# A change to a kernel

A Trainium2 kernel in Tile for eight cores. Each change is traced through the code before it is run; then its result is given, and at the end why.

## The inputs

From the reference program:

~~~python
D_MODEL = 1024
BATCH = 1
SEQ = 512
DEPTH = 2
GRID_W = 64
NA_WIN_ROWS = 8
NA_WIN_COLS = 16
NA_HEADS = 16
NA_HEAD_DIM = D_MODEL // NA_HEADS
MLA_HEADS = 16
MLA_Q_RANK = 384
MLA_KV_RANK = 256
MLA_NOPE = 64
MLA_ROPE = 32
MLA_V = 64
ROPE_BASE = 10000.0
Q_BLOCK = 128
PLE_DIM = 256
EPS = 1e-6
N_MIXERS = 2
N_A = (DEPTH + 1) // 2
N_B = DEPTH // 2
kernel_name = "hybrid_natten_mla_encoder"
_drawn_inputs = setup_float32
def setup_float32(seed: int = 0) -> dict:
    key = jax.random.key(0)
    ks = jax.random.split(key, 20)
    f32 = jnp.float32
    def w(k, shape, fan_in):
        return jax.random.normal(k, shape, f32) * fan_in ** -0.5
    def gain(k, shape):
        return 1.0 + 0.05 * jax.random.normal(k, shape, f32)
    na_in = 4 * NA_HEADS * NA_HEAD_DIM
    mla_in = MLA_Q_RANK + MLA_KV_RANK + MLA_ROPE + MLA_HEADS * MLA_V
    return {
        "x": jax.random.normal(ks[0], (BATCH, SEQ, D_MODEL), f32),
        "p": jax.random.normal(ks[1], (DEPTH, BATCH, SEQ, PLE_DIM), f32),
        "norm_g": gain(ks[2], (DEPTH, D_MODEL)),
        "na_w_in": w(ks[3], (N_A, D_MODEL, na_in), D_MODEL),
        "na_rpb": 0.1 * jax.random.normal(ks[4], (N_A, NA_HEADS, 2 * NA_WIN_ROWS - 1, 2 * NA_WIN_COLS - 1), f32),
        "na_w_out": w(ks[5], (N_A, NA_HEADS * NA_HEAD_DIM, D_MODEL), NA_HEADS * NA_HEAD_DIM),
        "mla_w_in": w(ks[6], (N_B, D_MODEL, mla_in), D_MODEL),
        "mla_q_norm": gain(ks[7], (N_B, MLA_Q_RANK)),
        "mla_w_qb": w(ks[8], (N_B, MLA_Q_RANK, MLA_HEADS * (MLA_NOPE + MLA_ROPE)), MLA_Q_RANK),
        "mla_kv_norm": gain(ks[9], (N_B, MLA_KV_RANK)),
        "mla_w_kvb": w(ks[10], (N_B, MLA_KV_RANK, MLA_HEADS * (MLA_NOPE + MLA_V)), MLA_KV_RANK),
        "mla_w_out": w(ks[11], (N_B, MLA_HEADS * MLA_V, D_MODEL), MLA_HEADS * MLA_V),
        "ple_norm": gain(ks[12], (DEPTH, D_MODEL)),
        "ple_w_gate": w(ks[13], (DEPTH, D_MODEL, D_MODEL), D_MODEL),
        "ple_w_proj": w(ks[14], (DEPTH, PLE_DIM, D_MODEL), PLE_DIM),
        "final_norm": gain(ks[15], (D_MODEL,)),
    }
def setup_float32(seed=0):
    import zlib
    import numpy as np
    out = dict(_drawn_inputs(seed))
    spreads = {}
    factors = {'norm_g': 6.554, 'na_rpb': 8.0, 'mla_q_norm': 8.0, 'mla_kv_norm': 8.0, 'ple_norm': 99.981}
    for name, (base, spread) in spreads.items():
        noise = np.random.default_rng([zlib.crc32(name.encode()), seed]).standard_normal(out[name].shape)
        drawn = base * np.exp(spread * noise) if base else spread * noise
        out[name] = __import__('jax').numpy.asarray(drawn.astype(out[name].dtype))
    for name, factor in factors.items():
        out[name] = (out[name] * factor).astype(out[name].dtype)
    return out
def setup_inputs():
    return {k: jnp.asarray(v).astype(jnp.bfloat16) for k, v in setup_float32(0).items()}
~~~

## The kernel

This version passes the check below. Parts that the changes do not touch are left out, as marked.

~~~python
import numpy as np
from concourse.replica_groups import get_cc_xor_peer_info
from concourse import mybir
import concourse.bass as bass
BF = mybir.dt.bfloat16
F32 = mybir.dt.float32
F16 = mybir.dt.float16
F32R = mybir.dt.float32r
A = mybir.AluOpType
ACTF = mybir.ActivationFunctionType
AX = mybir.AxisListType
ET = mybir.EngineType
GROUPS = [list(range(8))]
EPS = 1e-6
SC = 96.0 ** -0.5
def input_shard_spec():
    c8 = ("core_a", "core_b", "hbm")
    return {
        "p": (None, None, c8, None),
        "na_rpb": (None, c8, None, None),
        "mla_w_qb": (None, None, c8),
        "mla_w_kvb": (None, None, c8),
    }
ALIAS = {
    "xall": "xT", "wo1": "wr", "wg1": "xw",
    "h1": "h0", "hp1": "hp", "th1": "gs", "t3": "t1", "x2": "hpg",
    "sz1": "zs", "z1t": "zth", "ph1": "rB", "ob": "th", "hg1": "hg",
    "q1_0": "qz0", "q1_1": "qz1", "k1_0": "kTp", "k1_1": "zf", "v1": "vTp", "go": "gz",
    "oall": "wcl", "kraw0": "dlo", "kraw1": "dhi", "D": "BM", "pj1": "wk4",
}
def _tables():
    import ml_dtypes
    bf = ml_dtypes.bfloat16
    ident = np.eye(128, dtype=np.float32)
    rev = ident[::-1].copy()
    mask = np.zeros((128, 3, 32), np.float32)
    for ti, b in enumerate((0, 1, 3)):
        for pr in range(128):
            col = 16 * b + 15 - pr % 16
            st = min(max(col - 8, 0), 48)
            for cc in range(32):
                kc = 16 * b - 8 + cc
                if not (st <= kc < st + 16):
                    mask[pr, ti, cc] = -1e9
    pos = np.arange(512, dtype=np.float32)
    inv = (1.0 / (10000.0 ** (np.arange(0, 32, 2, dtype=np.float32) / 32))).astype(np.float32)
    ang = pos[:, None] * inv[None, :]
    c, s = np.cos(ang).T, np.sin(ang).T
    cs = np.concatenate([c, c, -s, s], 0)
    cs = (np.concatenate([cs, cs], 0) / 16).astype(np.float16)
    bfc = np.concatenate([ident, rev, mask.reshape(128, 96)], 1).astype(bf)
    c32 = np.concatenate([c, c], 0)
    s32 = np.concatenate([-s, s], 0)
    csk = np.stack([np.tile(c32, (4, 1)), np.tile(s32, (4, 1))], 1).astype(np.float32)
    return bfc, cs, csk
def kernel(tc, ins, outs):
# ... lines 57 to 61 left out
    out = outs[0]
    sync, act, dve, pool, pe = nc.sync, nc.scalar, nc.vector, nc.gpsimd, nc.tensor
    def after(inst, dep):
        tc.add_manual_dep(inst.ins, dep.ins.name,
                          mybir.DependencyInfo(mybir.DependencyClass.Sync, mybir.DependencyReason.DATA), reason="gate")
    with tc.sbuf_pool(name="sb", bufs=1) as P, tc.psum_pool(name="ps", bufs=1) as PS, \
            tc.manual_schedule(engines={ET.PE, ET.DVE, ET.Activation, ET.Pool, ET.SP}):
        def T(shape, dt, name, bufs=1):
            return P.tile(shape, dt, name=name, tag=ALIAS.get(name, name), bufs=bufs)
        def ptile(tag, bufs):
            return lambda shape, name, dt=F32: PS.tile(shape, dt, name=name, tag=tag, bufs=bufs)
        mmps, tpps, sps, smps = ptile("mm", 2), ptile("tp", 2), ptile("s", 2), ptile("sm", 2)
        wz = T([128, 512], BF, "warm")
        dve.memset(wz[:], 0.0)
        one1 = T([1, 1], F32, "one1")
        dve.memset(one1[:], 1.0)
        rpT = T([128, 2, 249], BF, "rpT")
        dve.memset(rpT[:], 0.0)
        epst = T([128, 1], F32, "epst")
        dve.memset(epst[:], EPS)
        dum = T([1, 1], F32, "dum")
        mh = T([128, 1], F32, "mh")
        dve.memset(mh[:], -0.5)
        def table(func):
            act.activation(dum[:], one1[:], func)
        table(ACTF.Sqrt)
        def warm(n, ps=None, cols=512):
            if ps is None:
                ps = smps([128, 512], "fill")
            for _ in range(n):
                pe.matmul(ps[:, 0:cols], lhsT=wz[:, 0:128], rhs=wz[:, 0:cols], start=True, stop=True)
        x = ins["x"][0]
        bfc = T([128, 352], BF, "bfc")
        xw = T([128, 8192], BF, "xw")
        xt = [xw[:, 1024 * t:1024 * t + 1024] for t in range(4)]
        wb = [xw[:, 4096 + 1024 * j:5120 + 1024 * j].rearrange("p (k n) -> p k n", k=8) for j in range(4)]
        grow = T([37, 128], BF, "grow")
        sync.dma_start(out=xt[0], in_=x[0:128, :])
        sync.dma_start(out=bfc[:], in_=bfc_d[:, :])
        sync.dma_start(out=grow[0:16, :], in_=ins["norm_g"].rearrange("i (k p) -> (i k) p", p=128))
        for t in range(1, 4):
            sync.dma_start(out=xt[t], in_=x[128 * t:128 * t + 128, :])
        pid = sync.partition_id()
        w_in = ins["na_w_in"][0].rearrange("(k p) n -> p k n", p=128)
        rpb = ins["na_rpb"]
        def window(h, a, n, b, m, lo, hi):
            sync.dma_start(out=rpT[16 * a + b:16 * (a + n - 1) + b + m, h, lo:hi],
                           in_=bass.AP(rpb, 465 * h - 8 + 31 * a + b + lo, [[31, n], [1, m], [1, hi - lo]]))
        for j in range(4):
            for s in range(2):
                sync.dma_start(out=wb[j][:, 4 * s:4 * s + 4, :],
                               in_=w_in[:, 4 * s:4 * s + 4, bass.ds(pid * 128 + 1024 * j, 128)])
            if j == 1:
                window(0, 1, 7, 0, 16, 0, 249)
                window(1, 0, 7, 0, 16, 0, 249)
                window(0, 0, 1, 0, 8, 8, 249)
                window(0, 0, 1, 8, 8, 0, 249)
                window(1, 7, 1, 0, 8, 0, 249)
                window(1, 7, 1, 8, 8, 0, 241)
        xo = T([64, 1024], BF, "xo")
        sync.dma_start(out=xo[:], in_=x[bass.ds(pid * 64, 64), :])
        po = T([64, 2, 256], BF, "po")
        sync.dma_start(out=po[:], in_=ins["p"][:, 0].rearrange("i t c -> t i c"))
        sync.dma_start(out=grow[16:32, :], in_=ins["ple_norm"].rearrange("i (k p) -> (i k) p", p=128))
        sync.dma_start(out=grow[32:35, :], in_=ins["mla_q_norm"][0].rearrange("(k p) -> k p", p=128))
        sync.dma_start(out=grow[35:37, :], in_=ins["mla_kv_norm"][0].rearrange("(k p) -> k p", p=128))
        def loadw(src, kt, n, name, split, gate=None):
            t = T([128, kt, n], BF, name)
            v = src.rearrange("(k p) n -> p k n", p=128)
            st = kt // split
            for s in range(split):
                i = sync.dma_start(out=t[:, s * st:(s + 1) * st, :], in_=v[:, s * st:(s + 1) * st, :])
                if gate is not None and s == 0:
                    after(i, gate)
            return t
        w1v = ins["mla_w_in"][0].rearrange("(k p) n -> p k n", p=128)
        pj0 = loadw(ins["ple_w_proj"][0], 2, 1024, "pj0", 2)
        wkr = T([128, 8, 32], BF, "wkr")
        sync.dma_start(out=wkr[:], in_=w1v[:, :, 640:672])
        wo0 = loadw(ins["na_w_out"][0], 8, 1024, "wo0", 8)
        wg0 = T([128, 8, 1024], BF, "wg0")
        wg0v = ins["ple_w_gate"][0].rearrange("(k p) n -> p k n", p=128)
        NG = 4
        for s in range(NG):
            sync.dma_start(out=wg0[:, s, :], in_=wg0v[:, s, :])
        idb, rev = bfc[:, 0:128], bfc[:, 128:256]
        maskc = bfc[:, 256:352].rearrange("p (t c) -> p t c", t=3)
        warm(5)
        gps = smps([128, 16], "gps", BF)
        pe.transpose(gps[:], grow[0:16, :], idb[0:16, 0:16])
        gT0 = T([128, 16], F32, "gT0")
        dve.tensor_copy(gT0[:], gps[:])
        zf = T([128, 640], F32, "zf")
        qz = [T([128, 512], F32R, f"qz{h}") for h in range(2)]
# ... lines 156 to 158 left out
        ones16 = T([128, 128], F16, "ones16")
        idf = T([128, 128], F32, "idf")
        onesf = T([128, 128], F32, "onesf")
        onesr = T([128, 128], F32R, "onesr")
        pool.memset(zf[:], 0.0)
        pool.memset(ones16[:], 1.0)
        pool.memset(onesf[:], 1.0)
        pool.tensor_copy(qz[0][64:128, :], zf[64:128, 0:512])
        pool.tensor_copy(qz[1][0:64, :], zf[0:64, 0:512])
        pool.tensor_copy(kTp[:].rearrange("p a b -> p (a b)"), zf[:])
        pool.memset(vTp[:], 0.0)
        pool.tensor_copy(onesr[:], onesf[:])
        pool.tensor_copy(id16[:], idb)
        pool.tensor_copy(idf[:], idb)
        ss = T([128, 4], F32, "ss")
        xT = T([128, 8, 512], F32R, "xT")
        wra = T([128, 4, 8, 128], F32R, "wr")
        wr = [wra[:, j] for j in range(4)]
        qp = mmps([128, 512], "qp")
        for t in range(4):
            jk = T([128, 1024], BF, "junk", bufs=2)
            act.activation(jk[:], xt[t], ACTF.Square, accum_out=ss[:, t:t + 1])
            tp = tpps([128, 8, 128], f"xtp{t}", BF)
            for k in range(8):
                pe.transpose(tp[:, k, :], xt[t][:, 128 * k:128 * k + 128], idb)
            if t in (1, 2):
                warm(2, qp)
            for lo, hi in (((0, 4), (4, 8)) if t == 0 else ((0, 8),)):
                dve.tensor_tensor(xT[:, lo:hi, 128 * t:128 * t + 128], tp[:, lo:hi],
                                  gT0[:, lo:hi].unsqueeze(2).broadcast_to([128, hi - lo, 128]), A.mult)
        rt = T([128, 4], F32, "rt")
        act.activation(rt[:], ss[:], ACTF.Sqrt, scale=1.0 / 1024, bias=epst[:])
        table(ACTF.Exp)
        rstd = T([128, 4], F32, "rstd")
        dve.reciprocal(rstd[:], rt[:])
        rhi = T([128, 4], F32R, "rhi")
        rlo = T([128, 4], F32, "rlo")
        dve.tensor_copy(rhi[:], rstd[:])
        dve.tensor_tensor(rlo[:], rstd[:], rhi[:], A.subtract)
        dhi = T([128, 4, 128], F32R, "dhi")
        dlo = T([128, 4, 128], F32R, "dlo")
        BM = T([128, 3, 2, 2, 8, 16], BF, "BM")
        for j in (0, 1):
            for k4 in range(4):
                pool.tensor_copy(wr[j][:, 2 * k4:2 * k4 + 2, :], wb[j][:, 2 * k4:2 * k4 + 2, :])
        CL = 0.125
        NP = ((0, 64), (64, 0))
        rB = T([128, 512], F32, "rB")
        r3d = rB[:].rearrange("p (r c) -> p r c", r=8)
        gT = T([128, 37], F32, "gT")
        gTc = T([128, 5], F32, "gTc")
        xoT = T([128, 8, 64], F16, "xoT")
        pT = T([128, 2, 2, 64], BF, "pT")
        pleB0 = T([128, 8, 64], F16, "pleB0")
        g1B = T([128, 8, 64], F16, "g1B")
        pleB1 = T([128, 8, 64], F16, "pleB1")
        wk4 = T([128, 8, 2, 128], BF, "wk4")
        pair = T([128, 64], F32, "pair")
        csx = T([128, 2, 512], F16, "csx")
        selz = T([128, 2, 128], F32, "selz")
        selb = T([128, 2, 128], F32R, "selb")
        vt = T([128, 5, 128], F16, "vt")
        zs = T([128, 512], F32, "zs")
        zth = T([128, 512], F32, "zth")
        sz = T([128, 512], F32, "sz")
        gz = T([128, 512], F16, "gz")
        o0 = T([128, 8, 64], F16, "o0")
        ccA = tc.collective(replica_groups=GROUPS, shared_outs=[o0[:]], sems=1)
        cA = ccA.__enter__()
        N = {n: [None] * 4 for n in ("S", "nm", "Pm", "rs", "ri", "di", "tp", "PT", "OT")}
        X = {}
        def proj(ps, j, ks=range(8), lo=0, hi=512):
            for k in ks:
                pe.matmul(ps[:, lo:hi], lhsT=wr[j][:, k, :], rhs=xT[:, k, lo:hi], start=(k == 0), stop=(k == 7))
        proj(qp, 0, lo=0, hi=256)
        proj(qp, 0, lo=256, hi=512)
        kp = mmps([128, 512], "kp")
        def n_dhi():
            dve.tensor_tensor(dhi[:], idf[:].unsqueeze(1).broadcast_to([128, 4, 128]),
                              rhi[:].unsqueeze(2).broadcast_to([128, 4, 128]), A.mult)
            for t in range(2):
                act.mul(dlo[:, t, :], idf[:], rlo[:, t:t + 1])
            dve.tensor_tensor(dlo[:, 2:4], idf[:].unsqueeze(1).broadcast_to([128, 2, 128]),
                              rlo[:, 2:4].unsqueeze(2).broadcast_to([128, 2, 128]), A.mult)
        def n_ka():
            proj(kp, 1, range(5, 8))
        def n_kb():
            proj(kp, 1, range(0, 5))
        def n_rBmm():
            X["rBp"] = smps([128, 512], "rBp")
            for e, d in enumerate((dhi, dlo)):
                pe.matmul(X["rBp"][:], lhsT=onesr[:], rhs=d[:].rearrange("p t c -> p (t c)"), start=(e == 0), stop=(e == 1))
        def n_rB():
            act.copy(rB[:], X["rBp"][:])
        def n_qz(h):
            sl = slice(64 * h, 64 * h + 64)
            dve.tensor_tensor(qz[h][sl].rearrange("p (b r c) -> p b r c", b=4, r=8),
                              qp[sl, :].rearrange("p (r b c) -> p b r c", r=8, b=4),
                              rB[sl, :].rearrange("p (r b c) -> p b r c", r=8, b=4), A.mult)
        def n_kT():
            dve.scalar_tensor_tensor(kTp[:, :, 8:72], kp[:].rearrange("p (r c) -> p r c", r=8), 0.125, r3d, A.mult, A.mult)
        def castw(j, i, eng):
            if eng == "ACT":
                act.copy(wr[j][:, 4 * i:4 * i + 4, :], wb[j][:, 4 * i:4 * i + 4, :])
            else:
                for k in (2 * i, 2 * i + 1):
                    pool.tensor_copy(wr[j][:, 2 * k:2 * k + 2, :], wb[j][:, 2 * k:2 * k + 2, :])
        def n_w2(i):
            castw(2, i, "ACT")
        def n_w3(i):
            castw(3, i, "ACT")
        def n_gp():
            X["gp"] = smps([128, 37], "gps2", BF)
            pe.transpose(X["gp"][:], grow[:], idb[0:37, 0:37])
        def n_gT():
            dve.tensor_copy(gT[:], X["gp"][:])
        def n_gTc():
            dve.tensor_scalar(gTc[:], gT[:, 32:37], CL, None, A.mult)
        def n_xo():
            X["xo"] = tpps([128, 8, 64], "xop", BF)
            for k in range(8):
                pe.transpose(X["xo"][:, k, :], xo[:, 128 * k:128 * k + 128], idb[0:64, 0:64])
        def n_xoT():
            act.copy(xoT[:], X["xo"][:])
        def n_pt():
            X["pt"] = tpps([128, 2, 2, 64], "ptp", BF)
            for i in range(2):
                for k in range(2):
                    pe.transpose(X["pt"][:, i, k, :], po[:, i, 128 * k:128 * k + 128], idb[0:64, 0:64])
        def n_pT():
            dve.tensor_scalar(pT[:], X["pt"][:], 0.5, None, A.mult)
        def n_B(th):
            ty, h = divmod(th, 10)
            base = rpT[:, h, :]
            for hf in range(2):
                tv = bass.AP(base.tensor, base.offset + 16 * hf, [list(base.ap[0]), [31, 8], [1, 16]])
                pool.tensor_tensor(BM[:, ty, h, hf], tv,
                                   maskc[:, ty, 16 * hf:16 * hf + 16].unsqueeze(1).broadcast_to([128, 8, 16]), A.add)
        def gain(t, c0):
            pool.tensor_copy(t[:], gT[:, c0:c0 + 8].unsqueeze(2).broadcast_to([128, 8, 64]))
        def n_pb0():
            gain(pleB0, 16)
        def n_g1B():
            gain(g1B, 8)
        def n_pb1():
            gain(pleB1, 24)
        def rope_cols(o, n, sc):
            wk4v = wk4[:].rearrange("p k m (e c) -> p k m e c", e=4)
            pool.tensor_copy(wk4v[:, :, o // 128, :, o % 128:o % 128 + n],
                             wkr[:, :, sc:sc + n].unsqueeze(2).broadcast_to([128, 8, 4, n]))
        def n_wk4a():
            rope_cols(0, 32, 0)
        def n_wk4b():
            rope_cols(128, 16, 16)
        def n_wk4c():
            rope_cols(144, 16, 0)
        def n_pair():
            pool.tensor_tensor(pair[:], idf[:, 0:64], idf[:, 64:128], A.add)
        def n_csx():
            pool.memset(csx[0:64, 0, :], 1.0 / 16)
            pool.memset(csx[64:128, 1, :], 1.0 / 16)
        def n_sel():
            pool.memset(selz[:], 0.0)
            for h in range(2):
                n0, p0 = NP[h]
                pool.memset(selz[0:64, h, n0:n0 + 64], 1.0)
                pool.memset(selz[64:128, h, p0:p0 + 64], 1.0)
            pool.tensor_copy(selb[:], selz[:])
        def n_S(b):
            S = N["S"][b] = (sps if b < 2 else smps)([128, 2, 256], f"S{b}")
            for h in range(2):
                pe.matmul(S[:, h, :], lhsT=rev, rhs=BM[:, (0, 1, 1, 2)[b], h].rearrange("p a b c -> p (a b c)"), start=True, stop=False)
                pe.matmul(S[:, h, :], lhsT=qz[h][:, 128 * b:128 * b + 128],
                          rhs=kTp[:, :, 16 * b:16 * b + 32].rearrange("p r (f c) -> p f r c", f=2), start=False, stop=True)
        def n_m(b):
            N["nm"][b] = T([128, 2], F32, "nm", bufs=4)
            dve.tensor_reduce(N["nm"][b][:], N["S"][b][:], AX.X, A.max, negate=True)
        def n_e(b):
            N["Pm"][b] = T([128, 2, 256], F16, "Pm", bufs=3)
            N["rs"][b] = T([128, 2], F32, "rs", bufs=4)
            for h in range(2):
                act.activation(N["Pm"][b][:, h, :], N["S"][b][:, h, :], ACTF.Exp, bias=N["nm"][b][:, h:h + 1], scale=1.0,
                               accum_out=N["rs"][b][:, h:h + 1])
        def n_r(b):
            N["ri"][b] = T([128, 2], F32, "ri", bufs=4)
            dve.reciprocal(N["ri"][b][:], N["rs"][b][:])
        def n_d(b):
            N["di"][b] = T([128, 2, 128], F16, "di", bufs=3)
            (dve if b in (0, 1) else pool).tensor_tensor(
                N["di"][b][:], id16[:].unsqueeze(1).broadcast_to([128, 2, 128]),
                N["ri"][b][:].unsqueeze(2).broadcast_to([128, 2, 128]), A.mult)
        def n_t(b):
            tp = N["tp"][b] = tpps([128, 2, 2, 128], f"ptp{b}")
            for h in range(2):
                for hf in range(2):
                    pe.matmul(tp[:, h, hf, :], lhsT=N["Pm"][b][:, h, 128 * hf:128 * hf + 128], rhs=N["di"][b][:, h, :],
                              start=True, stop=True)
        def n_P(b):
            N["PT"][b] = T([128, 2, 2, 128], F16, "PT", bufs=3)
            if b in (2,):
                dve.tensor_copy(N["PT"][b][:], N["tp"][b][:])
            else:
                act.copy(N["PT"][b][:], N["tp"][b][:])
        def n_O(b):
            OT = N["OT"][b] = (mmps if b < 2 else sps)([128, 128], f"OT{b}")
            for hf in range(2):
                for h in range(2):
                    pe.matmul(OT[64 * h:64 * h + 64, :], lhsT=vt[:, b + hf, 64 * h:64 * h + 64],
                              rhs=N["PT"][b][:, h, hf, :], start=(hf == 0), stop=(hf == 1))
        def n_g(b):
            X["g"] = dve.scalar_tensor_tensor(gz[:].rearrange("p (r c) -> p r c", r=8)[:, :, 16 * b:16 * b + 16],
                                              N["OT"][b][:].rearrange("p (r c) -> p r c", r=8), 0.5,
                                              sz[:].rearrange("p (r c) -> p r c", r=8)[:, :, 16 * b:16 * b + 16], A.mult, A.mult)
        def n_va():
            X["vp"] = mmps([128, 512], "vp")
            proj(X["vp"], 2, range(0, 4))
        def n_vb():
            proj(X["vp"], 2, range(4, 8))
        def n_vT():
            v3d = X["vp"][:].rearrange("p (r c) -> p r c", r=8)
            dve.tensor_tensor(vTp[:, 1:4], v3d[:, :, 8:56].rearrange("p r (t c) -> p t r c", t=3),
                              r3d[:, :, 8:56].rearrange("p r (t c) -> p t r c", t=3), A.mult)
            dve.tensor_tensor(vTp[:, 0, :, 8:16], v3d[:, :, 0:8], r3d[:, :, 0:8], A.mult)
            dve.tensor_tensor(vTp[:, 4, :, 0:8], v3d[:, :, 56:64], r3d[:, :, 56:64], A.mult)
        def n_vtp():
            X["vtp"] = tpps([128, 5, 128], "vtp", F16)
            for t in range(5):
                pe.transpose(X["vtp"][:, t, :], vTp[:, t].rearrange("p r c -> p (r c)"), id16[:])
        def n_vt():
            dve.tensor_copy(vt[:], X["vtp"][:])
        def n_za():
            X["zp"] = mmps([128, 512], "zp")
            proj(X["zp"], 3, range(0, 4))
        def n_zb():
            proj(X["zp"], 3, range(4, 8))
        def n_zs():
            dve.tensor_tensor(zs[:], X["zp"][:], rB[:], A.mult)
        def n_zth():
            act.activation(zth[:], zs[:], ACTF.Tanh, scale=0.5)
        def n_sz():
            dve.scalar_tensor_tensor(sz[:], zth[:], 1.0, zs[:], A.add, A.mult)
        def n_w():
            warm(2)
        NE = {n[2:]: f for n, f in locals().items() if n[:2] == "n_"}
        for step in (
            "B00 dhi B01 rBmm kb rB B11 w20 qz1 pair w21 B10 ka qz0 w30 B21 "
            "va w31 kT B20 S0 csx xo m0 gp S2 xoT gT pt e0 S1 m2 "
            "pb1 vb pb0 m1 e2 wk4a r0 pT S3 d0 e1 gTc vT t0 sel za "
            "P0 r2 m3 g1B vtp r1 e3 d2 d1 zb vt wk4c r3 d3 t1 zs "
            "t2 P1 wk4b P2 zth O1 t3 sz O0 P3 O2 g0 O3 g1 g2 w "
            "g3 "
        ).split():
            if step in NE:
                NE[step]()
            else:
                n = next(n for n in (step[:-1], step[:-2]) if n in NE)
                NE[n](int(step[len(n):]))
        g_last = X["g"]
        pp0 = smps([128, 8, 64], "pp0")
        for n in range(8):
            for k in range(2):
                pe.matmul(pp0[:, n, :], lhsT=pj0[:, k, 128 * n:128 * n + 128], rhs=pT[:, 0, k, :], start=(k == 0), stop=(k == 1))
        table(ACTF.Sqrt)
        ph0 = T([128, 8, 64], F16, "ph0")
        act.copy(ph0[:], pp0[:])
        inc = cA.remote_dma_broadcast_einops(o0[:], gz[:].rearrange("p (s f) -> p s f", s=8), remote_sem=cA.sems[0],
                                             rearrange="R p S f -> S p R f")
        cA.wait_inc(cA.sems[0], inc, acquire=[o0[:]])
        ccA.__exit__(None, None, None)
        call = T([128, 8, 3, 64], F16, "call")
        kall = T([128, 8, 3, 64], F16, "kall")
        rall = T([128, 8, 4], F32, "rall")
        xall = T([128, 8, 8, 64], F16, "xall")
        ccB = tc.collective(replica_groups=GROUPS, shared_outs=[call[:], kall[:], rall[:], xall[:]], sems=4)
        cB = ccB.__enter__()
        for s in range(NG, 8):
            i = sync.dma_start(out=wg0[:, s, :], in_=wg0v[:, s, :])
            if s == NG:
                after(i, g_last)
        wcl = T([128, 8, 640], BF, "wcl")
        for s in range(4):
            sync.dma_start(out=wcl[:, 2 * s:2 * s + 2, :], in_=w1v[:, 2 * s:2 * s + 2, 0:640])
        csk = T([128, 2, 64], F32, "csk")
        sync.dma_start(out=csk[:], in_=csk_d[:, :, bass.ds(pid * 64, 64)])
        wqb = T([128, 3, 192], BF, "wqb")
        sync.dma_start(out=wqb[:], in_=ins["mla_w_qb"][0].rearrange("(k p) n -> p k n", p=128))
        wkvb = T([128, 2, 256], BF, "wkvb")
        sync.dma_start(out=wkvb[:], in_=ins["mla_w_kvb"][0].rearrange("(k p) n -> p k n", p=128))
        for h in range(2):
            sl = slice(64 - 64 * h, 128 - 64 * h)
            sync.dma_start(out=csx[sl, h, :], in_=cs_d[sl, :])
        wzh = T([128, 8, 128], BF, "wzh")
        ph0g = T([128, 8, 64], F16, "ph0g")
        pool.tensor_tensor(ph0g[:], ph0[:], g1B[:], A.mult)
        H2 = ((0, 4), (4, 8))
        def matT(w, act_t, name):
            res = []
            for a, (lo, hi) in enumerate(H2):
                ps = mmps([128, 4, 64], f"{name}{a}")
                for m in range(lo, hi):
                    for k in range(8):
                        pe.matmul(ps[:, m - lo, :], lhsT=w[:, k, 128 * m:128 * m + 128], rhs=act_t[:, k, :],
                                  start=(k == 0), stop=(k == 7))
                res.append(ps)
            return res
        yps = matT(wo0, o0, "yp")
        h0 = T([128, 8, 64], F32, "h0")
        hg = T([128, 8, 64], F16, "hg")
        sq = T([128, 8, 64], F16, "sq", bufs=2)
        for a, (lo, hi) in enumerate(H2):
            dve.tensor_tensor(h0[:, lo:hi], yps[a][:], xoT[:, lo:hi], A.add)
            dve.tensor_tensor(hg[:, lo:hi], h0[:, lo:hi], pleB0[:, lo:hi], A.mult)
            act.activation(sq[:, lo:hi], h0[:, lo:hi], ACTF.Square, scale=1.0 / 32)
        hp = T([128, 8, 64], F16, "hp")
        pool.tensor_tensor(hp[:], h0[:], ph0[:], A.add)
        hpg = T([128, 8, 64], F16, "hpg")
        pool.tensor_tensor(hpg[:], hp[:], g1B[:], A.mult)
        gps_ = [mmps([128, 4, 64], f"gp{a}") for a in range(2)]
        def gate0(a, ks):
            for m in range(4 * a, 4 * a + 4):
                for k in ks:
                    pe.matmul(gps_[a][:, m - 4 * a, :], lhsT=wg0[:, k, 128 * m:128 * m + 128], rhs=hg[:, k, :],
                              start=(k == 0 and m == 4 * a), stop=(k == 7), skip_group_check=True)
        gate0(0, range(0, 4))
        gate0(1, range(0, 4))
        s0 = smps([128, 64], "s0")
        for m in range(8):
            pe.matmul(s0[:], lhsT=ones16[:], rhs=sq[:, m, :], start=(m == 0), stop=(m == 7))
        gate0(0, range(4, 8))
        gate0(1, range(4, 8))
        rt0 = T([128, 64], F32, "rt0")
        act.activation(rt0[:], s0[:], ACTF.Sqrt, bias=epst[:])
        table(ACTF.Exp)
        r0 = T([128, 64], F32, "r0")
        dve.reciprocal(r0[:], rt0[:])
        gs = T([128, 8, 64], F32, "gs")
        th = T([128, 8, 64], F16, "th")
        t1 = T([128, 8, 64], F16, "t1")
        x1g = T([128, 8, 64], F16, "x1g")
        for a, (lo, hi) in enumerate(H2):
            dve.tensor_tensor(gs[:, lo:hi], gps_[a][:], r0[:].unsqueeze(1).broadcast_to([128, 4, 64]), A.mult)
            act.activation(th[:, lo:hi], gs[:, lo:hi], ACTF.Tanh, scale=0.5)
        table(ACTF.Sqrt)
        for a, (lo, hi) in enumerate(H2):
            dve.tensor_tensor(t1[:, lo:hi], th[:, lo:hi], ph0g[:, lo:hi], A.mult)
            dve.tensor_tensor(x1g[:, lo:hi], t1[:, lo:hi], hpg[:, lo:hi], A.add)
        t2 = T([128, 8, 64], F16, "t2")
        dve.tensor_tensor(t2[:], th[:], ph0[:], A.mult)
        x1 = T([128, 8, 64], F16, "x1")
        dve.tensor_tensor(x1[:], t2[:], hp[:], A.add)
        cpq = mmps([128, 3, 64], "cpq")
        cpk = mmps([128, 2, 64], "cpk")
        kr = smps([128, 2, 64], "kr")
        warm(7, cpq[:].rearrange("p m t -> p (m t)"), 192)
        def latent(ks, start):
            for ps, w, n in ((kr, [wk4[:, :, m, :] for m in range(2)], 2),
                             (cpk, [wcl[:, :, 128 * m:128 * m + 128] for m in (3, 4)], 2),
                             (cpq, [wcl[:, :, 128 * m:128 * m + 128] for m in range(3)], 3)):
                for m in range(n):
                    for k in ks:
                        pe.matmul(ps[:, m, :], lhsT=w[m][:, k, :], rhs=x1g[:, k, :], start=(k == 0 and m == 0), stop=(k == 7),
                                  skip_group_check=True)
        latent(range(0, 4), True)
        latent(range(4, 8), False)
        csend = T([128, 3, 64], F16, "csend")
        ksend = T([128, 3, 64], F16, "ksend")
        csq = T([128, 5, 64], F16, "csq")
        sq1 = T([128, 8, 64], F16, "sq", bufs=2)
        act.activation(sq1[:], x1[:], ACTF.Square, scale=1.0 / 32)
        krt = T([128, 2, 64], F32, "krt")
        dve.tensor_tensor(krt[:], kr[:], csk[:], A.mult)
        act.activation(csq[:, 3:5, :], cpk[:], ACTF.Square, scale=1.0 / 16)
        dve.tensor_tensor(ksend[:, 0:2, :], cpk[:], gTc[:, 3:5].unsqueeze(2).broadcast_to([128, 2, 64]), A.mult)
        dve.tensor_tensor(ksend[:, 2, :], krt[:, 0, :], krt[:, 1, :], A.add)
        act.activation(csq[:, 0:3, :], cpq[:], ACTF.Square, scale=1.0 / 16)
        c_last = dve.tensor_tensor(csend[:], cpq[:], gTc[:, 0:3].unsqueeze(2).broadcast_to([128, 3, 64]), A.mult)
        W1 = {}
        def slab(name, key, j, s, e, gate=None):
            if key not in W1:
                W1[key] = T([128, 2 if key == "pj1" else 8, 1024], BF, key)
            i = sync.dma_start(out=W1[key][:, s:e, :],
                               in_=ins[name][j].rearrange("(k p) n -> p k n", p=128)[:, s:e, :])
            if gate is not None:
                after(i, gate)
        inck = cB.remote_dma_broadcast_einops(kall[:].rearrange("p r m t -> p r (m t)"), ksend[:].rearrange("p m t -> p (m t)"),
                                              remote_sem=cB.sems[3], repeat="R p f -> S p R f")
        inc0 = cB.remote_dma_broadcast_einops(call[:].rearrange("p r m t -> p r (m t)"), csend[:].rearrange("p m t -> p (m t)"),
                                              remote_sem=cB.sems[0], repeat="R p f -> S p R f")
        wq1 = T([128, 3, 2, 128], BF, "wq1")
        wkn = T([128, 2, 2, 64], BF, "wkn")
        wqv = wqb[:].rearrange("p k (h c) -> p k h c", h=2)
        wkv = wkvb[:].rearrange("p k (h c) -> p k h c", h=2)
# ... lines 551 to 554 left out
        pool.tensor_copy(wkn[:], wkv[:, :, :, 0:64])
        st = smps([128, 3], "st")
        for c, (src, lo, n) in enumerate(((sq1, 0, 8), (csq, 0, 3), (csq, 3, 2))):
            for m in range(n):
                for e in range(2):
                    pe.matmul(st[64 * e:64 * e + 64, c:c + 1], lhsT=src[:, lo + m, :], rhs=ones16[:, 0:1],
                              start=(m == 0), stop=(m == n - 1))
        kps = mmps([128, 512], "k1p")
        warm(6, kps)
        vv = T([128, 3], F32, "vv")
        ep = T([128, 1], F32, "ep")
        dve.tensor_scalar(vv[:, 0:1], st[:, 0:1], EPS, None, A.add)
        dve.tensor_scalar(ep[:], st[:, 0:1], EPS, EPS * EPS, A.mult, A.add)
        dve.tensor_scalar(vv[:, 1:2], st[:, 1:2], 256.0 / 384, ep[:], A.mult, A.add)
        dve.tensor_scalar(vv[:, 2:3], st[:, 2:3], ep[:], None, A.add)
# ... lines 570 to 574 left out
        QS = 1.0 / 16
# ... lines 576 to 607 left out
        def wts2():
            for k in range(4, 8):
                slab("ple_w_gate", "wg1", 1, k, k + 1, W1["go"] if k == 4 else None)
# ... lines 611 to 616 left out
        D = T([128, 8, 64], F32R, "D")
# ... lines 618 to 626 left out
        RND = [(0, 0), (0, 1), (1, 0), (1, 1), (0, 2), (1, 2), (0, 3), (1, 3)]
        M = {n: [None] * 8 for n in ("S", "mx", "nb", "Pm", "rs", "ri", "di", "tp", "PT")}
        def e_D(_):
            dve.tensor_tensor(D[:], pair[:].unsqueeze(1).broadcast_to([128, 8, 64]), rall[:, :, 2:3].broadcast_to([128, 8, 64]), A.mult)
        def e_psc(_):
            for e in range(2):
                pool.tensor_copy(psc[64 * e:64 * e + 64], rall[64 * e:64 * e + 64, e::2, :])
        def e_x1n(_):
            W1["xn"] = dve.tensor_tensor(x1n[:], x1g[:], r1B[:].unsqueeze(1).broadcast_to([128, 8, 64]), A.mult)
        def e_xall(_):
            inc2 = cB.remote_dma_broadcast_einops(xall[:].rearrange("p r k t -> p r (k t)"), x1n[:].rearrange("p k t -> p (k t)"),
                                                  remote_sem=cB.sems[2], repeat="R p f -> S p R f")
            cB.wait_inc(cB.sems[2], inc2, acquire=[xall[:]])
            ccB.__exit__(None, None, None)
            W1["ccC"] = tc.collective(replica_groups=GROUPS, shared_outs=[o1r[:]], sems=1)
            W1["cC"] = W1["ccC"].__enter__()
            wts1()
        def e_kr(h):
            n0 = NP[h][0]
            act.copy(kraw[h][n0:n0 + 64, :], kps[n0:n0 + 64, :])
        def e_rp(h):
            p0 = NP[h][1]
            pool.tensor_copy(kraw[h][p0:p0 + 64, :].rearrange("p (r t) -> p r t", r=8), kall[p0:p0 + 64, :, 2, :])
        def e_qmm(h):
            for k in range(3):
                pe.matmul(qps[h][:], lhsT=wq1[:, k, h, :], rhs=call[:, :, k, :], start=(k == 0), stop=(k == 2))
        def e_rk(h):
            pe.matmul(rk[h][:], lhsT=selb[:, h, :], rhs=D[:].rearrange("p r t -> p (r t)"), start=True, stop=True)
        def e_q(h):
            dve.tensor_tensor(q1[h][:], qps[h][:], csx[:, h, :], A.mult)
        def e_k(h):
            dve.tensor_tensor(k1[h][:], kraw[h][:], rk[h][:], A.mult)
        def e_vmm(t):
            for k in range(2):
                for e in range(2):
                    pe.matmul(v1p[64 * e:64 * e + 64, t, :].rearrange("p (h d) -> p h d", h=2), lhsT=kall[:, 2 * t + e, k, :],
                              rhs=wkv[:, k, :, 64:128], start=(k == 0), stop=(k == 1))
        def e_v(t):
            act.mul(v1[:, t, :], v1p[:, t, :], psc[:, t, 3:4])
        def e_S(R):
            h, b = RND[R]
            S = M["S"][R] = (sps if R % 2 else smps)([128, 512], f"T{R}")
            pe.matmul(S[:], lhsT=q1[h][:, 128 * b:128 * b + 128], rhs=k1[h][:], start=True, stop=True)
        def e_m(R):
            M["mx"][R] = T([128, 1], F32, "mx1", bufs=4)
            dve.tensor_reduce(M["mx"][R][:], M["S"][R][:], AX.X, A.max)
        def e_n(R):
            M["nb"][R] = T([128, 1], F32, "nb1", bufs=4)
            dve.tensor_scalar(M["nb"][R][:], M["mx"][R][:], psc[:, RND[R][1], 1:2], None, A.mult)
        def e_e(R):
            M["Pm"][R] = T([128, 512], F16, "Pm1", bufs=4)
            M["rs"][R] = T([128, 1], F32, "rs1", bufs=4)
            act.activation(M["Pm"][R][:], M["S"][R][:], ACTF.Exp, bias=M["nb"][R][:], scale=psc[:, RND[R][1], 0:1],
                           accum_out=M["rs"][R][:])
        def e_r(R):
            M["ri"][R] = T([128, 1], F32, "ri1", bufs=4)
            dve.reciprocal(M["ri"][R][:], M["rs"][R][:])
        def e_d(R):
            M["di"][R] = T([128, 128], F16, "di1", bufs=4)
            (dve if R in (7,) else pool).tensor_scalar(M["di"][R][:], id16[:], M["ri"][R][:], None, A.mult)
        def e_t(R):
            tp = M["tp"][R] = tpps([128, 4, 128], f"qtp{R}")
            for kk in range(4):
                pe.matmul(tp[:, kk, :], lhsT=M["Pm"][R][:, 128 * kk:128 * kk + 128], rhs=M["di"][R][:], start=True, stop=True)
        def e_P(R):
            M["PT"][R] = T([128, 4, 128], F16, "PT1", bufs=4)
            if R in (0, 3, 4, 6):
                dve.tensor_copy(M["PT"][R][:], M["tp"][R][:])
            else:
                act.copy(M["PT"][R][:], M["tp"][R][:])
        def e_O(R):
            h, b = RND[R]
            if "a" not in W1:
                W1["a"] = mmps([128, 256], "O1a")
            if b > 1 and "b" not in W1:
                W1["b"] = sps([128, 256], "O1b")
            for kk in range(4):
                pe.matmul(W1["ab"[b // 2]][64 * h:64 * h + 64, 128 * (b % 2):128 * (b % 2) + 128],
                          lhsT=v1[:, kk, 64 * h:64 * h + 64], rhs=M["PT"][R][:, kk, :], start=(kk == 0), stop=(kk == 3))
        def z_ps():
            if "z" not in W1:
                W1["z"] = mmps([128, 512], "z1p")
            return W1["z"]
        def e_w(_):
            warm(2, z_ps())
        def e_z(k):
            pe.matmul(z_ps()[:], lhsT=wzh[:, k, :], rhs=xall[:, :, k, :], start=(k == 0), stop=(k == 7))
        def e_zt(_):
            act.activation(z1t[:], z_ps()[:], ACTF.Tanh, scale=0.5)
        def e_sz(_):
            dve.scalar_tensor_tensor(sz1[:], z1t[:], 1.0, z_ps()[:], A.add, A.mult)
        def e_go(e):
            W1["go"] = dve.scalar_tensor_tensor(go[:, 256 * e:256 * e + 256], W1["ab"[e]][:], 0.5, sz1[:, 256 * e:256 * e + 256], A.mult, A.mult)
        EMIT = {n[2:]: f for n, f in locals().items() if n[:2] == "e_"}
# ... lines 721 to 748 left out
        oall = [oallt[:, e] for e in range(2)]
# ... lines 750 to 756 left out
        for a, (lo, hi) in enumerate(H2):
# ... lines 758 to 761 left out
        g1 = [mmps([128, 256], f"g1p{e}") for e in range(2)]
        def gate1(e, ks):
            for k in ks:
                for hf in range(2):
                    pe.matmul(g1[e][64 * hf:64 * hf + 64, :], lhsT=hg1[:, k, :],
                              rhs=W1["wg1"][:, k, 512 * hf + 256 * e:512 * hf + 256 * e + 256], start=(k == 0), stop=(k == 7))
# ... lines 768 to 785 left out
        t3 = T([128, 512], F16, "t3")
# ... lines 787 to 806 left out
        r3 = T([128, 1], F32, "r3")
# ... lines 808 to 812 left out
        for arm in tc.SwitchCoreId([mybir.EngineType.Pool, mybir.EngineType.SP, mybir.EngineType.Activation], n=512):
# ... lines 814 to 824 left out
            for e in range(2):
                sl = slice(256 * e, 256 * e + 256)
                cD.wait_inc(cD.sems[e], got, acquire=[oall[e]])
                sync.dma_start(out=ov[0][:, 1:8, sl], in_=oall[e][0:64, 1:8])
                act.dma_start(out=ov[1][:, 1:8, sl], in_=oall[e][64:128, 1:8])
        ccD.__exit__(None, None, None)
~~~

## The check

Each version is built for the chip and then run in the instruction-level simulator with its race detector on. The run must end, and the outputs must be finite and agree with the reference within bounds. A version can fail by a data race, a semaphore race, a deadlock, NaN or inf, wrong values, a read of memory that it has not written, or a refusal by the build. The simulator fills memory that was never written with NaN and refuses most reads of bytes that still belong to an earlier tile. Tile gives a tile its slot at its first write; tiles of one tag take their slots in the order in which the code first writes them, while other ready work may be reordered; a deadlock over slots is found when the kernel is built.

## Change 1, to the kernel above

~~~diff
--- before.py
+++ after.py
@@ -22,11 +22,11 @@
         "mla_w_kvb": (None, None, c8),
     }
 ALIAS = {
-    "xall": "xT", "wo1": "wr", "wg1": "xw",
+    "xall": "xT", "wg1": "xw",
     "h1": "h0", "hp1": "hp", "th1": "gs", "t3": "t1", "x2": "hpg",
     "sz1": "zs", "z1t": "zth", "ph1": "rB", "ob": "th", "hg1": "hg",
     "q1_0": "qz0", "q1_1": "qz1", "k1_0": "kTp", "k1_1": "zf", "v1": "vTp", "go": "gz",
-    "oall": "wcl", "kraw0": "dlo", "kraw1": "dhi", "D": "BM", "pj1": "wk4",
+    "oall": "wcl", "kraw1": "dhi", "D": "BM", "pj1": "wk4",
 }
 def _tables():
     import ml_dtypes
@@ -75,7 +75,7 @@
         dve.memset(wz[:], 0.0)
         one1 = T([1, 1], F32, "one1")
         dve.memset(one1[:], 1.0)
-        rpT = T([128, 2, 249], BF, "rpT")
+        rpT = T([128, 2, 256], BF, "rpT")
         dve.memset(rpT[:], 0.0)
         epst = T([128, 1], F32, "epst")
         dve.memset(epst[:], EPS)
@@ -84,7 +84,7 @@
         dve.memset(mh[:], -0.5)
         def table(func):
             act.activation(dum[:], one1[:], func)
-        table(ACTF.Sqrt)
+        table(ACTF.Exp)
         def warm(n, ps=None, cols=512):
             if ps is None:
                 ps = smps([128, 512], "fill")
@@ -104,20 +104,20 @@
         pid = sync.partition_id()
         w_in = ins["na_w_in"][0].rearrange("(k p) n -> p k n", p=128)
         rpb = ins["na_rpb"]
-        def window(h, a, n, b, m, lo, hi):
-            sync.dma_start(out=rpT[16 * a + b:16 * (a + n - 1) + b + m, h, lo:hi],
+        def window(h, a, n, b, m, lo, hi, eng=sync):
+            eng.dma_start(out=rpT[16 * a + b:16 * (a + n - 1) + b + m, h, lo:hi],
                            in_=bass.AP(rpb, 465 * h - 8 + 31 * a + b + lo, [[31, n], [1, m], [1, hi - lo]]))
+        window(0, 0, 1, 0, 8, 8, 249, act)
+        window(0, 0, 1, 8, 8, 0, 249, act)
+        window(1, 7, 1, 0, 8, 0, 249, act)
+        window(1, 7, 1, 8, 8, 0, 241, act)
         for j in range(4):
             for s in range(2):
                 sync.dma_start(out=wb[j][:, 4 * s:4 * s + 4, :],
                                in_=w_in[:, 4 * s:4 * s + 4, bass.ds(pid * 128 + 1024 * j, 128)])
             if j == 1:
-                window(0, 1, 7, 0, 16, 0, 249)
-                window(1, 0, 7, 0, 16, 0, 249)
-                window(0, 0, 1, 0, 8, 8, 249)
-                window(0, 0, 1, 8, 8, 0, 249)
-                window(1, 7, 1, 0, 8, 0, 249)
-                window(1, 7, 1, 8, 8, 0, 241)
+                window(0, 1, 7, 0, 16, 0, 256)
+                window(1, 0, 7, 0, 16, 0, 256)
         xo = T([64, 1024], BF, "xo")
         sync.dma_start(out=xo[:], in_=x[bass.ds(pid * 64, 64), :])
         po = T([64, 2, 256], BF, "po")
@@ -137,7 +137,6 @@
         w1v = ins["mla_w_in"][0].rearrange("(k p) n -> p k n", p=128)
         pj0 = loadw(ins["ple_w_proj"][0], 2, 1024, "pj0", 2)
         wkr = T([128, 8, 32], BF, "wkr")
-        sync.dma_start(out=wkr[:], in_=w1v[:, :, 640:672])
         wo0 = loadw(ins["na_w_out"][0], 8, 1024, "wo0", 8)
         wg0 = T([128, 8, 1024], BF, "wg0")
         wg0v = ins["ple_w_gate"][0].rearrange("(k p) n -> p k n", p=128)
@@ -171,36 +170,47 @@
         pool.tensor_copy(id16[:], idb)
         pool.tensor_copy(idf[:], idb)
         ss = T([128, 4], F32, "ss")
-        xT = T([128, 8, 512], F32R, "xT")
-        wra = T([128, 4, 8, 128], F32R, "wr")
-        wr = [wra[:, j] for j in range(4)]
+        xT = T([128, 8, 512], F16, "xT")
         qp = mmps([128, 512], "qp")
+        kp = mmps([128, 512], "kp")
+        def proj(ps, j, ks=range(8), lo=0, hi=512):
+            for k in ks:
+                pe.matmul(ps[:, lo:hi], lhsT=wb[j][:, k, :], rhs=xT[:, k, lo:hi], start=(k == 0), stop=(k == 7))
+        ve0 = T([128, 4], F32, "ve0")
+        rstd = T([128, 4], F32, "rstd")
+        dhi = T([128, 4, 128], F32R, "dhi")
+        def diag(lo, hi):
+            pool.tensor_scalar(ve0[:, lo:hi], ss[:, lo:hi], 1.0 / 1024, EPS, A.mult, A.add)
+            pool.tensor_tensor(rstd[:, lo:hi], ve0[:, lo:hi], mh[:].broadcast_to([128, hi - lo]), A.pow)
+            pool.tensor_tensor(dhi[:, lo:hi], idf[:].unsqueeze(1).broadcast_to([128, hi - lo, 128]),
+                               rstd[:, lo:hi].unsqueeze(2).broadcast_to([128, hi - lo, 128]), A.mult)
         for t in range(4):
             jk = T([128, 1024], BF, "junk", bufs=2)
             act.activation(jk[:], xt[t], ACTF.Square, accum_out=ss[:, t:t + 1])
-            tp = tpps([128, 8, 128], f"xtp{t}", BF)
-            for k in range(8):
-                pe.transpose(tp[:, k, :], xt[t][:, 128 * k:128 * k + 128], idb)
-            if t in (1, 2):
+            cols = slice(128 * t, 128 * t + 128)
+            if t < 3:
+                tp = tpps([128, 8, 128], f"xtp{t}", BF)
+                parts = [(tp, 0, 8)]
+            else:
+                parts = [(tpps([128, 8, 128], "xtp3", BF), 0, 4), (smps([128, 8, 128], "xtp4", BF), 4, 8)]
+            for tp, a, b in parts:
+                for k in range(a, b):
+                    pe.transpose(tp[:, k, :], xt[t][:, 128 * k:128 * k + 128], idb)
+            if t == 1:
                 warm(2, qp)
-            for lo, hi in (((0, 4), (4, 8)) if t == 0 else ((0, 8),)):
-                dve.tensor_tensor(xT[:, lo:hi, 128 * t:128 * t + 128], tp[:, lo:hi],
+            if t == 2:
+                proj(qp, 0, lo=0, hi=256)
+                proj(kp, 1, lo=0, hi=256)
+                diag(0, 3)
+            if t == 3:
+                proj(qp, 0, lo=256, hi=384)
+                for k in range(4, 8):
+                    act.mul(xT[:, k, cols], parts[1][0][:, k, :], gT0[:, k:k + 1])
+                diag(3, 4)
+            for lo, hi in (((0, 4), (4, 8)) if t == 0 else ((0, parts[0][2]),)):
+                dve.tensor_tensor(xT[:, lo:hi, cols], parts[0][0][:, lo:hi],
                                   gT0[:, lo:hi].unsqueeze(2).broadcast_to([128, hi - lo, 128]), A.mult)
-        rt = T([128, 4], F32, "rt")
-        act.activation(rt[:], ss[:], ACTF.Sqrt, scale=1.0 / 1024, bias=epst[:])
-        table(ACTF.Exp)
-        rstd = T([128, 4], F32, "rstd")
-        dve.reciprocal(rstd[:], rt[:])
-        rhi = T([128, 4], F32R, "rhi")
-        rlo = T([128, 4], F32, "rlo")
-        dve.tensor_copy(rhi[:], rstd[:])
-        dve.tensor_tensor(rlo[:], rstd[:], rhi[:], A.subtract)
-        dhi = T([128, 4, 128], F32R, "dhi")
-        dlo = T([128, 4, 128], F32R, "dlo")
         BM = T([128, 3, 2, 2, 8, 16], BF, "BM")
-        for j in (0, 1):
-            for k4 in range(4):
-                pool.tensor_copy(wr[j][:, 2 * k4:2 * k4 + 2, :], wb[j][:, 2 * k4:2 * k4 + 2, :])
         CL = 0.125
         NP = ((0, 64), (64, 0))
         rB = T([128, 512], F32, "rB")
@@ -227,29 +237,11 @@
         cA = ccA.__enter__()
         N = {n: [None] * 4 for n in ("S", "nm", "Pm", "rs", "ri", "di", "tp", "PT", "OT")}
         X = {}
-        def proj(ps, j, ks=range(8), lo=0, hi=512):
-            for k in ks:
-                pe.matmul(ps[:, lo:hi], lhsT=wr[j][:, k, :], rhs=xT[:, k, lo:hi], start=(k == 0), stop=(k == 7))
-        proj(qp, 0, lo=0, hi=256)
-        proj(qp, 0, lo=256, hi=512)
-        kp = mmps([128, 512], "kp")
-        def n_dhi():
-            dve.tensor_tensor(dhi[:], idf[:].unsqueeze(1).broadcast_to([128, 4, 128]),
-                              rhi[:].unsqueeze(2).broadcast_to([128, 4, 128]), A.mult)
-            for t in range(2):
-                act.mul(dlo[:, t, :], idf[:], rlo[:, t:t + 1])
-            dve.tensor_tensor(dlo[:, 2:4], idf[:].unsqueeze(1).broadcast_to([128, 2, 128]),
-                              rlo[:, 2:4].unsqueeze(2).broadcast_to([128, 2, 128]), A.mult)
-        def n_ka():
-            proj(kp, 1, range(5, 8))
-        def n_kb():
-            proj(kp, 1, range(0, 5))
-        def n_rBmm():
-            X["rBp"] = smps([128, 512], "rBp")
-            for e, d in enumerate((dhi, dlo)):
-                pe.matmul(X["rBp"][:], lhsT=onesr[:], rhs=d[:].rearrange("p t c -> p (t c)"), start=(e == 0), stop=(e == 1))
-        def n_rB():
-            act.copy(rB[:], X["rBp"][:])
+        X["rBp"] = smps([128, 512], "rBp")
+        pe.matmul(X["rBp"][:], lhsT=onesr[:], rhs=dhi[:].rearrange("p t c -> p (t c)"), start=True, stop=True)
+        proj(qp, 0, lo=384, hi=512)
+        proj(kp, 1, lo=256, hi=512)
+        act.copy(rB[:], X["rBp"][:])
         def n_qz(h):
             sl = slice(64 * h, 64 * h + 64)
             dve.tensor_tensor(qz[h][sl].rearrange("p (b r c) -> p b r c", b=4, r=8),
@@ -257,16 +249,6 @@
                               rB[sl, :].rearrange("p (r b c) -> p b r c", r=8, b=4), A.mult)
         def n_kT():
             dve.scalar_tensor_tensor(kTp[:, :, 8:72], kp[:].rearrange("p (r c) -> p r c", r=8), 0.125, r3d, A.mult, A.mult)
-        def castw(j, i, eng):
-            if eng == "ACT":
-                act.copy(wr[j][:, 4 * i:4 * i + 4, :], wb[j][:, 4 * i:4 * i + 4, :])
-            else:
-                for k in (2 * i, 2 * i + 1):
-                    pool.tensor_copy(wr[j][:, 2 * k:2 * k + 2, :], wb[j][:, 2 * k:2 * k + 2, :])
-        def n_w2(i):
-            castw(2, i, "ACT")
-        def n_w3(i):
-            castw(3, i, "ACT")
         def n_gp():
             X["gp"] = smps([128, 37], "gps2", BF)
             pe.transpose(X["gp"][:], grow[:], idb[0:37, 0:37])
@@ -401,8 +383,8 @@
             warm(2)
         NE = {n[2:]: f for n, f in locals().items() if n[:2] == "n_"}
         for step in (
-            "B00 dhi B01 rBmm kb rB B11 w20 qz1 pair w21 B10 ka qz0 w30 B21 "
-            "va w31 kT B20 S0 csx xo m0 gp S2 xoT gT pt e0 S1 m2 "
+            "B00 B01 B11 qz1 pair B10 qz0 B21 "
+            "va kT B20 S0 csx xo m0 gp S2 xoT gT pt e0 S1 m2 "
             "pb1 vb pb0 m1 e2 wk4a r0 pT S3 d0 e1 gTc vT t0 sel za "
             "P0 r2 m3 g1B vtp r1 e3 d2 d1 zb vt wk4c r3 d3 t1 zs "
             "t2 P1 wk4b P2 zth O1 t3 sz O0 P3 O2 g0 O3 g1 g2 w "
@@ -435,6 +417,7 @@
             i = sync.dma_start(out=wg0[:, s, :], in_=wg0v[:, s, :])
             if s == NG:
                 after(i, g_last)
+        sync.dma_start(out=wkr[:], in_=w1v[:, :, 640:672])
         wcl = T([128, 8, 640], BF, "wcl")
         for s in range(4):
             sync.dma_start(out=wcl[:, 2 * s:2 * s + 2, :], in_=w1v[:, 2 * s:2 * s + 2, 0:640])
~~~

### Trace

1. Hunks in order.
   - ALIAS: `wo1` and `kraw0` lose their shared tags, so each gets its own.
   - `rpT` widens from 249 to 256 columns; the first table becomes Exp.
   - `window` gains `eng`. Four edge windows go to the act queue before the weight loads, and the two large ones read 256 columns.
   - The early `wkr` load is deleted.
   - `xT` becomes F16 and the F32R weight copies `wr` vanish. `proj` reads `wb`, `diag` runs on Pool, and the projections interleave with the four x tiles. Tags touched: mm, tp, sm.
   - `rt`, `rhi`, `rlo`, `dlo` go, and the `n_dhi`, `n_ka`, `n_kb`, `n_rBmm`, `n_rB`, `n_w2`, `n_w3` steps go with them.
   - The step list drops those names. The `wkr` load reappears after `ccB` is entered.

2. Space per partition. Gone: `wr` at 4*8*128*4 = 16384 bytes and half of `xT` (8192), besides `dlo` and three small tiles. New: `wo1` in its own slot at 8*1024*2 = 16384 if it keeps the `slab` shape (the call lies in the partly left-out wts1), `kraw0` where `dlo` was, and `ve0`. `rpT` grows by 28 bytes. `xall` needs 8*8*64*2 = 8192 in the `xT` slot, whose new size is 8*512*2 = 8192. The visible total shrinks.

3. Does a wider window leave its DRAM region? Each core has 2*465 = 930 elements. For `window(0, 1, 7, 0, 16, 0, 256)` the start is -8+31 = 23 and the last element is 23+186+15+255 = 479. For h=1, a=0 the start is 457 and the last is 457+186+15+255 = 913. Act windows: the first starts at -8+8 = 0, the second at -8+8 = 0; the third ends at 457+217+7+248 = 929, and the fourth at 457+217+8+7+240 = 929. All are inside.

4. Are the act windows ordered after the fill? `dve.memset(rpT[:], 0.0)` is traced earlier and touches the same bytes, so Tile adds the wait. Windows of h=0 write partitions 0-7, 8-15 and 16-127; those of h=1 write 0-111, 112-119 and 120-127. They are disjoint. `n_B` reads at most column 16+217+15 = 248, all covered by the memset or a window.

5. Operand check for the new `proj`: the stationary operand is `wb` in bf16 and the moving one is `xT` in fp16. Two 16-bit dtypes meet in one matmul, as with `wo0` against `o0`. The Trainium skill does not state a rule on mixing them. Accumulation stays fp32 in PSUM. `xT` values are about 6.5 times a unit normal, far inside fp16 range.

6. Loop over t.
   - t=0: DVE writes `xT` columns 0-127 in two parts.
   - t=1: `warm(2, qp)` runs, then columns 128-255 are written.
   - t=2: `proj(qp, 0, lo=0, hi=256)` and `proj(kp, 1, lo=0, hi=256)` read columns 0-255, already written. `diag(0, 3)` reads `ss` columns 0-2, written by the three Squares.
   - t=3: `proj(qp, 0, lo=256, hi=384)` reads columns written at t=2. ACT writes k 4-7 of the last columns and DVE writes k 0-3.
   - After the loop, columns 384-511 and `kp` 256-511 are projected.

   Each column group finishes its eight k before the next group in that bank opens. The PSUM page says that `first_mm` clears bits over the bank, not data, so finished sums survive.

7. Could ACT and DVE meet in one bank at t=3? `xtp3` has tag tp and `xtp4` has tag sm, 8*128*2 = 2048 bytes each, one bank each. DVE reads `parts[0]` and ACT reads `parts[1]`. Separate banks close it.

8. Slots of tag sm: `fill`, `gps`, `xtp4`, `rBp`, `gps2`. `xtp4` follows `fill`, which ends with its matmuls. `rBp` follows `gps`, released by the `gT0` copy. `gps2` follows `xtp4`, released by four `act.mul`. Tag mm: `qp`, `kp`, then `vp` after both qz steps, then `zp` after `kT`. No cycle appears.

9. `diag` on Pool: `ve0`, `rstd` and `dhi` are SBUF tiles, so the ban on PSUM for GpSimd is not touched. `mh` is set to -0.5 by DVE early, so pow gives the reciprocal root. `idf` is written before by `pool.tensor_copy(idf[:], idb)`. Dropping the low part leaves only the F32R rounding of `rstd`, a small relative error. Whether Pool accepts pow is not settled by the printed lines.

10. Removed steps: does anything still call them? The list has no `dhi`, `rBmm`, `kb`, `rB`, `w20`, `ka` or `w31`. `r3d` and `n_qz` read `rB`, now written by `act.copy(rB[:], X["rBp"][:])` before the list runs. That closes.

11. The moved `wkr` load. Who writes `wkr` before its first read? The tile is still made early by `wkr = T([128, 8, 32], BF, "wkr")`, and its tag is its own. The deleted line was the writer at that place. The only printed writer now is `sync.dma_start(out=wkr[:], in_=w1v[:, :, 640:672])`, after the loop `for s in range(NG, 8)`, hence after the whole step list.

12. Where is it read? `rope_cols` does `pool.tensor_copy(wk4v[...], wkr[:, :, sc:sc + n]...)`. The list still holds `wk4a` (columns 0-31), `wk4c` (0-15) and `wk4b` (16-31). These steps call it before `g3` and before `ccA` is waited on, so all three reads are traced ahead of the write.

13. Could Tile turn this into a correct order? Its hook tracks accesses as they are traced, so a read followed by a later write is write-after-read: the DMA is made to wait for the Pool copies, not the reverse. The DMA also sits on the SP queue behind a `wg0` load gated by `after(i, g_last)`. At `wk4a` no write of `wkr` exists to wait on, so the copy takes bytes never filled. `wk4` would then feed `latent` through `kr`, but the read itself comes first.

14. Forecast. Step 12 is certain on every schedule: three Pool copies read `wkr` ahead of its only visible write. The simulator should stop at the read of unwritten memory. A build objection to a tile used before it has a slot, or NaN noticed further on, is a less likely label for the same fault. The remaining accesses close, with pow on Pool the only unsettled one.

Verdict before the run: it reads memory that it has not written, or goes out of bounds (chance of passing: 3 in 100).

### Result

The version read memory that it had not written, or went out of bounds.

~~~text
concourse.bass_interp.WorkerFailure: Worker process crashed during simulation: 1 (exit code 1), 2 (exit code 1), 3 (exit code 1), 4 (exit code 1), 5 (exit code 1), 6 (exit code 1), 7 (exit code 1), 8 (exit code 1)
Worker 1 raised RuntimeError: Attempt to read data for sbuf tensor wkr_149 (id: 18) accessed memory that's uninitialized
(The other workers' errors are in this exception's `raised`, and on stderr.)
~~~

## Trying a fix

Steps 11 to 13 found this fault: the uninitialized `wkr_149` is the `wkr` of the `rope_cols` copies. One repair is to load `wkr` before the step list; placing it behind the first four `wg0` loads keeps the change's aim of a later transfer.

~~~diff
--- before.py
+++ after.py
@@ -144,4 +144,5 @@
         for s in range(NG):
             sync.dma_start(out=wg0[:, s, :], in_=wg0v[:, s, :])
+        sync.dma_start(out=wkr[:], in_=w1v[:, :, 640:672])
         idb, rev = bfc[:, 0:128], bfc[:, 128:256]
         maskc = bfc[:, 256:352].rearrange("p (t c) -> p t c", t=3)
@@ -418,5 +419,4 @@
             if s == NG:
                 after(i, g_last)
-        sync.dma_start(out=wkr[:], in_=w1v[:, :, 640:672])
         wcl = T([128, 8, 640], BF, "wcl")
         for s in range(4):
~~~

The load now precedes `wk4a`, `wk4c` and `wk4b` in the trace, so each Pool copy waits for it. No tile or space is added, and nothing ahead of the load on its queue needs those copies. What remains is what the first fault may have hidden: the accuracy of fp16 `xT` and of `dhi` without its low part, and left-out lines that may use a removed name. A pass is likely. Chance of passing: 85 in 100.

The patched version gave wrong values.

~~~text
AssertionError: relative error 2.421156e-02 > 2e-2
assert 0.024211563997344396 < 0.02
~~~

### A second try, on top of the first

The uninitialized read is gone, and a value fault that it hid now shows: relative error 2.421156e-02 against 2e-2. The kernel before the change split `rstd` into `rhi` and `rlo` and summed `dhi` and `dlo` into `rBp`. The change keeps only `dhi`, an F32R tile, so one rounding of `rstd` scales all of a token's q, k and v. The gains carry a factor 6.554, and softmax turns a relative slip of a large logit into an absolute one; a winning logit feels this common scale more than independent roundings. That makes it the likelier cause than fp16 `xT`, which also rounds. A repair can give back the low part; doing it inside `diag` keeps the Pool work, the fp16 `xT` and the direct use of `wb`.

~~~diff
--- before.py
+++ after.py
@@ -181,4 +181,7 @@
         rstd = T([128, 4], F32, "rstd")
         dhi = T([128, 4, 128], F32R, "dhi")
+        rhi = T([128, 4], F32R, "rhi")
+        rlo = T([128, 4], F32, "rlo")
+        dlo = T([128, 4, 128], F32R, "dlo")
         def diag(lo, hi):
             pool.tensor_scalar(ve0[:, lo:hi], ss[:, lo:hi], 1.0 / 1024, EPS, A.mult, A.add)
@@ -186,4 +189,8 @@
             pool.tensor_tensor(dhi[:, lo:hi], idf[:].unsqueeze(1).broadcast_to([128, hi - lo, 128]),
                                rstd[:, lo:hi].unsqueeze(2).broadcast_to([128, hi - lo, 128]), A.mult)
+            pool.tensor_copy(rhi[:, lo:hi], rstd[:, lo:hi])
+            pool.tensor_tensor(rlo[:, lo:hi], rstd[:, lo:hi], rhi[:, lo:hi], A.subtract)
+            pool.tensor_tensor(dlo[:, lo:hi], idf[:].unsqueeze(1).broadcast_to([128, hi - lo, 128]),
+                               rlo[:, lo:hi].unsqueeze(2).broadcast_to([128, hi - lo, 128]), A.mult)
         for t in range(4):
             jk = T([128, 1024], BF, "junk", bufs=2)
@@ -240,5 +247,6 @@
         X = {}
         X["rBp"] = smps([128, 512], "rBp")
-        pe.matmul(X["rBp"][:], lhsT=onesr[:], rhs=dhi[:].rearrange("p t c -> p (t c)"), start=True, stop=True)
+        for e, d in enumerate((dhi, dlo)):
+            pe.matmul(X["rBp"][:], lhsT=onesr[:], rhs=d[:].rearrange("p t c -> p (t c)"), start=(e == 0), stop=(e == 1))
         proj(qp, 0, lo=384, hi=512)
         proj(kp, 1, lo=256, hi=512)
~~~

`rBp` again sums a high and a low part, so `rB` is close to fp32. The new tiles take 2048 + 16 + 16 bytes per partition, less than what the change freed, and each Pool operation stays on its own partitions. The risk is that fp16 `xT` alone keeps the error above 2e-2; the excess is about a fifth of the bound, and the split removes only one of two roundings. A pass is somewhat more likely than not. Chance of passing: 60 in 100.

The patched version passed the check.

The first try's run shows that the early `wkr` load cures the read; the last, not run on a chip, shows that restoring the low part brings the values within bounds. fp16 `xT` stayed, so alone it does not break the bound, though its share of the error was not measured. The patch cures both faults. It gives up the `wkr` load's place after `ccB` is entered and the single matmul into `rBp`, and it adds work on Pool.

## Why change 1 failed

The deciding rule is that dependencies follow the traced order, which is how Tile tracks the accesses to a tile. A copy traced before the load can depend on no write, and the load has to follow the copy. Before the change the load stood ahead of the step list. A chip would be harmed too (not run): `wk4` would be filled from whatever SBUF held, and `latent` multiplies it into `kr`.

The second fault is one of precision. A factor common to a whole token does not average out over the head dimension as independent roundings do. In the scale of q and k, its slip grows with the logit before the softmax. `rB` also scales v and, through `zs`, the z path. The pair `rhi` and `rlo` had kept this factor close to fp32. The last two runs differ only by the low part, so its loss carried the error over the bound; that the error grew through the logits is inferred and was not measured.

The trace in hindsight. Steps 11 to 13 decided the first fault.

Step 9 misjudged the second. It says that dropping the low part leaves "only the F32R rounding of `rstd`, a small relative error"; the first try's run exceeded the bound with that rounding, and the patched version, with the low part back, passed. Step 9 also left Pool `A.pow` open: the patched version keeps it and passes in the simulator.

Step 8 is incomplete in "Slots of tag sm: `fill`, `gps`, `xtp4`, `rBp`, `gps2`": the step list also emits `S2`, `S3` and, in its step `w`, a second `fill`, all made by `smps`, and `pp0` comes after it; tag mm likewise goes on to `OT0` and `OT1`. What it says of the tiles it names holds: the `gp` step precedes `S2`, so `gps2` takes the slot after `xtp4`.

Step 5's mixed bf16 and fp16 operands, and its fp16 `xT`, are kept in the patched version.

To carry over. When a load is moved later in a Tile kernel, find every read of its tile, including those reached through a step list of names, and check that each is emitted after the load's new place. When a high and low split is dropped, follow the rounding to where it is amplified before calling it small.
